# A change to a kernel

A Trainium2 kernel in Tile. Each change is traced through the code before it is run; then its result is given, and at the end why.

## The inputs

From the reference program:

~~~python
D_MODEL = 2048
BATCH = 1
SEQ = 256
DEPTH = 1
N_SUB = 3
D_FF = 5632
POOL_WINDOWS = (2, 4, 8, 16)
POOL_GROUPS = len(POOL_WINDOWS)
POOL_GROUP_W = D_MODEL // 8
POOL_W = POOL_GROUPS * POOL_GROUP_W
HEAD_DIM = 64
N_HEADS = 16
N_KV_HEADS = 2
GQA_GROUP = N_HEADS // N_KV_HEADS
WINDOW = 128
BLK = 128
NUM_BUCKETS = 32
MAX_EXACT = NUM_BUCKETS // 2
REL_MAX_DIST = 128
EPS = 1e-6
NEG_INF = -1e30
IN_SPLITS = (POOL_W, N_HEADS * HEAD_DIM, N_KV_HEADS * HEAD_DIM, N_KV_HEADS * HEAD_DIM, D_MODEL, D_MODEL)
IN_W = sum(IN_SPLITS)
kernel_name = "hybrid_pool_swa_gated_macaron_block"
_drawn_inputs = setup_inputs
def setup_inputs(seed: int = 0) -> dict:
    key = jax.random.key(seed)
    ks = jax.random.split(key, 24)
    L = DEPTH
    def dense(k, shape, fan_in):
        return jax.random.normal(k, shape, jnp.float32) * (fan_in ** -0.5)
    def gain(k, shape, s=0.05):
        return 1.0 + s * jax.random.normal(k, shape, jnp.float32)
    return {
        "x": jax.random.normal(ks[0], (BATCH, SEQ, D_MODEL), jnp.float32),
        "c": jax.random.normal(ks[1], (BATCH, D_MODEL), jnp.float32),
        "w_ada": dense(ks[2], (L, D_MODEL, 3 * N_SUB * D_MODEL), D_MODEL),
        "b_ada": 0.02 * jax.random.normal(ks[3], (L, 3 * N_SUB * D_MODEL), jnp.float32),
        "g_ffn1": gain(ks[4], (L, D_MODEL)),
        "w_ffn1_gu": dense(ks[5], (L, D_MODEL, 2 * D_FF), D_MODEL),
        "w_ffn1_down": dense(ks[6], (L, D_FF, D_MODEL), D_FF),
        "g_mix": gain(ks[7], (L, D_MODEL)),
        "w_in": dense(ks[8], (L, D_MODEL, IN_W), D_MODEL),
        "pool_mix": dense(ks[9], (L, POOL_GROUPS, POOL_GROUP_W, POOL_GROUP_W), POOL_GROUP_W),
        "pool_scale": gain(ks[10], (L, POOL_W), 0.1),
        "w_pool_up": dense(ks[11], (L, POOL_W, D_MODEL), POOL_W),
        "q_gain": gain(ks[12], (L, HEAD_DIM)),
        "k_gain": gain(ks[13], (L, HEAD_DIM)),
        "sinks": jax.random.normal(ks[14], (L, N_HEADS), jnp.float32),
        "rel_bias": 0.5 * jax.random.normal(ks[15], (NUM_BUCKETS, N_HEADS), jnp.float32),
        "w_attn_up": dense(ks[16], (L, N_HEADS * HEAD_DIM, D_MODEL), N_HEADS * HEAD_DIM),
        "w_o": dense(ks[17], (L, D_MODEL, D_MODEL), D_MODEL),
        "g_ffn2": gain(ks[18], (L, D_MODEL)),
        "w_ffn2_gu": dense(ks[19], (L, D_MODEL, 2 * D_FF), D_MODEL),
        "w_ffn2_down": dense(ks[20], (L, D_FF, D_MODEL), D_FF),
    }
def setup_inputs(seed=0):
    import zlib
    import numpy as np
    out = dict(_drawn_inputs(seed))
    spreads = {}
    factors = {'g_ffn1': 2.735,
     'g_mix': 3.112,
     'q_gain': 8.0,
     'k_gain': 8.0,
     'sinks': 21.376,
     'g_ffn2': 3.079}
    for name, (base, spread) in spreads.items():
        noise = np.random.default_rng([zlib.crc32(name.encode()), seed]).standard_normal(out[name].shape)
        drawn = base * np.exp(spread * noise) if base else spread * noise
        out[name] = __import__('jax').numpy.asarray(drawn.astype(out[name].dtype))
    for name, factor in factors.items():
        out[name] = (out[name] * factor).astype(out[name].dtype)
    return out
~~~

## The kernel

This version passes the check below. Parts that the changes do not touch are left out, as marked.

~~~python
from contextlib import ExitStack
import concourse.bass as bass
import concourse.tile as tile
from concourse import mybir
from concourse._compat import with_exitstack
from concourse.masks import make_identity
F32 = mybir.dt.float32
F32R = mybir.dt.float32r
BF16 = mybir.dt.bfloat16
AF = mybir.ActivationFunctionType
ALU = mybir.AluOpType
AX = mybir.AxisListType
P = 128
D = 2048
S = 256
T = S // P
DFF = 5632
KD = D // P
KF = DFF // P
NH, NKV, HD = 16, 2, 64
POOL_WINDOWS = (2, 4, 8, 16)
PW = 1024
GW = 256
EPS = 1e-6
NEG = -1e30
CW = 512
# ... lines 27 to 37 stand in the diff
                pool_mix, pool_scale, w_pool_up, q_gain, k_gain, sinks, rel_bias, w_attn_up,
                w_o, g_ffn2, w_ffn2_gu, w_ffn2_down, pool_w, onehot, out):
    nc = tc.nc
    pool = lambda name, bufs=1, **kw: ctx.enter_context(tc.tile_pool(name=name, bufs=bufs, **kw))
    const = pool("const")
    sb = pool("sb")
    ps = pool("ps", space=bass.MemoryType.PSUM)
    dram = pool("dram", space=bass.MemoryType.DRAM)
    uid = [0]
    def nm(s):
        uid[0] += 1
        return f"{s}_{uid[0]}"
    def t_(shape, tag, bufs=1, dt=F32):
        return sb.tile(list(shape), dt, tag=tag, bufs=bufs, name=nm(tag))
    cur, rr = [0], [0]
    def bank_at(i, shape):
        return ps.tile(list(shape), F32, tag=f"bank{i}", name=nm("bank"))
    def bank(shape=(P, CW)):
        rr[0] = (rr[0] + 1) % 4
        return bank_at((1 - cur[0]) * 4 + rr[0], shape)
    ident = const.tile([P, P], F32, name="ident")
    make_identity(nc, ident)
    ones_f = const.tile([P, P], F32, name="ones_f")
# ... lines 61 to 73 stand in the diff
        w = a.shape[1]
        hi = t_([P, w], "t2", T2, F32R)
        lo = t_([P, w], "t2", T2, F32R)
        nc.scalar.copy(hi, a)
        nc.vector.tensor_tensor(lo, a, hi.bitcast(F32), ALU.subtract)
# ... lines 79 to 85 stand in the diff
        m = mcol[:, j, k:k + n]
        nc.vector.tensor_reduce(m, d, AX.X, ALU.add)
        i, o = j // 3, j % 3
        bc = bcol[:, (2 * i + o) * KD + k:(2 * i + o) * KD + k + n]
        if o == 0:
            nc.vector.tensor_tensor(m, m, bc, ALU.add)
        else:
            nc.vector.scalar_tensor_tensor(out=m, in0=m, scalar=1.0, in1=bc, op0=ALU.add, op1=ALU.add)
            nc.vector.tensor_tensor(m, m, gcol[:, i * KD + k:i * KD + k + n], ALU.mult)
    def ada_item(j, c0, i, a):
        if i == 0:
            a.append(t_([P, SW], "acc", 2))
            if j % 3 == 2:
                nc.gpsimd.memset(a[0], 0.0)
                nc.sync.dma_start(a[0][0:1, :], b_ada[0:1, j * D + c0:j * D + c0 + SW])
        raw = t_([P, 2, SW], "raw", RAW)
        nc.sync.dma_start(raw, ada_v[:, 2 * i:2 * i + 2, j * D + c0:j * D + c0 + SW])
        for k in range(2):
            sc = cs[:, 2 * i + k:2 * i + k + 1]
            if i == k == 0 and j % 3 != 2:
                nc.vector.tensor_scalar_mul(a[0], raw[:, k, :], sc)
            else:
                nc.vector.scalar_tensor_tensor(out=a[0], in0=raw[:, k, :], scalar=sc, in1=a[0],
                                               op0=ALU.mult, op1=ALU.add)
        if i < 7:
# ... lines 111 to 130 stand in the diff
    class Set:
        def __init__(self, w, nk, cols, stat, flip=True):
            self.w, self.nk, self.stat = w, nk, stat
            c0, cw = self.cols = cols
            self.chunks = [(o, min(CW, cw - o)) for o in range(0, cw, CW)]
            if flip:
                cur[0] = 1 - cur[0]
            self.banks = [[bank_at(cur[0] * 4 + 2 * t + i, (P, w)) for i, (_, w) in enumerate(self.chunks)]
                          for t in range(T)]
        def load(self, k0, n):
            c0, cw = self.cols
# ... lines 142 to 148 stand in the diff
                wh, wl = wx[:, 0, :], wx[:, 1, :]
            else:
# ... lines 151 to 157 stand in the diff
            first, last = k == k0, k == (self.nk if k1 is None else k1) - 1
            sl = slice(t * P, (t + 1) * P)
            ch = [(i, slice(*self.chunks[i])) for i in range(len(self.chunks))]
            ch = [(i, slice(o.start, o.start + o.stop)) for i, o in ch if chunks is None or i in chunks]
            for i, o in ch:
                nc.tensor.matmul(self.banks[t][i], hi[:, sl], wh[:, o], start=first, stop=False)
            for i, o in ch:
                nc.tensor.matmul(self.banks[t][i], lo[:, sl], wh[:, o], start=False, stop=False)
            for i, o in ch:
                nc.tensor.matmul(self.banks[t][i], hi[:, sl], wl[:, o], start=False, stop=last)
        def step(self, k, raw_k, k0=0, k1=None):
            item = self.prep(k, raw_k)
            for t in range(T):
                self.mm(item, t, None, k0, k1)
    def run(s, hooks=None, k0=0, k1=None):
        grp = min(2 * SW // s.cols[1], 4)
        k1 = s.nk if k1 is None else k1
        for ka in range(k0, k1, grp):
            n = min(grp, k1 - ka)
            raw = s.load(ka, n)
            for k in range(n):
                s.step(ka + k, raw[:, k, :])
                if hooks and (ka + k) in hooks:
                    hooks[ka + k]()
            sidec[0] += sidec[1]
            while side and sidec[0] >= 1:
                sidec[0] -= 1
                side.pop(0)()
        return s.banks
    def pair_T(src, f0, dst_fn):
        b = bank()
        for f in range(2):
            for t in range(T):
                nc.tensor.transpose(b[:, (2 * f + t) * P:(2 * f + t + 1) * P], src(t, f0 + f), ident)
        dst_fn(f0, b)
    ssq = const.tile([P, T, 5], F32, name="ssq")
    nc.gpsimd.memset(ssq, 2 * EPS)
    st = const.tile([P, 8, T], F32, name="st")
    def sumsq(t, n):
        junk = t_([P, CW], "junk", 1, BF16)
        nc.scalar.activation(junk, x_sb[:, t, n * CW:(n + 1) * CW], AF.Square, scale=(D / 2) ** -0.5,
                             accum_out=ssq[:, t, n:n + 1])
    def rsqrt2(v2, s0, r0, a):
        nc.scalar.activation(s0, v2, AF.Sqrt, scale=0.5)
        nc.vector.reciprocal(r0, s0)
        if v2.shape[1] == 1:
            nc.vector.scalar_tensor_tensor(out=a, in0=v2, scalar=r0, in1=r0, op0=ALU.mult, op1=ALU.mult)
        else:
            nc.vector.tensor_tensor(a, r0, r0, ALU.mult)
            nc.vector.tensor_tensor(a, a, v2, ALU.mult)
        nc.vector.tensor_scalar(a, a, -0.25, 1.5, ALU.mult, ALU.add)
    def rstd(t):
        v2, s0, r0, a = (st[:, i, t:t + 1] for i in range(4))
        nc.vector.tensor_reduce(v2, ssq[:, t, :], AX.X, ALU.add)
        rsqrt2(v2, s0, r0, a)
    def scaled(n, t):
        xn = t_([P, CW], "t2", T2)
        nc.vector.tensor_scalar(xn, x_sb[:, t, n * CW:(n + 1) * CW], st[:, 2, t:t + 1], st[:, 3, t:t + 1],
                                ALU.mult, ALU.mult)
        return xn
    def h_T(xn):
        b = bank()
# ... lines 220 to 237 stand in the diff
            nc.vector.tensor_tensor(hl[e], h, hh[e].bitcast(F32), ALU.subtract)
    def h_tok(n, t, jb, hh, hl):
# ... lines 240 to 264 stand in the diff
                nc.vector.tensor_tensor(x_sb[:, t, cs_], x_sb[:, t, cs_], y, ALU.add)
                after(t, (c0 + i * CW) // CW)
    def sqrt_table():
        nc.scalar.activation(st[:, 6, 0:1], ssq[:, 1, 1:2], AF.Sqrt)
    def tail(s, c0, jgate, after):
        items = []
# ... lines 271 to 292 stand in the diff
        n = nxt(lambda k: (hh[:, k, :], hl[:, k, :]))
        items = []
# ... lines 295 to 310 stand in the diff
        run(n, {5: ht(2), 9: ht(3)}, TAIL)
        return n.banks, hh, hl
    def store_T(src, f0, n, actT):
        def dst(f, b):
            k = f0 // P + f
            nc.scalar.copy(actT[:, k:k + 2, :].rearrange("p a b -> p (a b)"), b)
        return [lambda f=f: pair_T(lambda t, f: src[:, t, f * P:(f + 1) * P], f, dst) for f in range(0, n // P, 2)]
    def silu_to(sg, g):
        for t in range(T):
            for i in range(len(g[0])):
                nc.scalar.activation(sg[:, t, i * CW:(i + 1) * CW], g[t][i], AF.Silu)
    def times(sg, u):
        for t in range(T):
            for i in range(len(u[0])):
                a = sg[:, t, i * CW:(i + 1) * CW]
                nc.vector.tensor_tensor(a, u[t][i], a, ALU.mult)
    def hook(fs):
        return {3: lambda: [f() for f in fs]} if fs else None
    def ffn(w_gu, w_down, hh, hl, actT, f0, pend, sg, g, jgate, after):
        stat = lambda k: (hh[:, k, :], hl[:, k, :])
        while f0 < DFF:
            fw = min(SW, DFF - f0)
            if sg is None:
                if g is None:
                    g = run(Set(w_gu, KD, (f0, fw), stat), hook(pend))
                    pend = []
                sg = t_([P, T, fw], "sg", 1)
                silu_to(sg, g)
                g = None
            times(sg, run(Set(w_gu, KD, (DFF + f0, fw), stat), hook(pend)))
# ... lines 341 to 385 stand in the diff
    bcol = const.tile([P, KB], F32, name="bcol")
    grow = t_([KG, P], "t2", T2)
    for i, g in enumerate((g_ffn1, g_mix, g_ffn2, pool_scale)):
        n = g.shape[1] // P
        nc.sync.dma_start(grow[i * KD:i * KD + n, :], g[0].rearrange("(k p) -> k p", p=P))
    brow = t_([KB, P], "t2", T2)
    for i in range(3):
        nc.sync.dma_start(brow[2 * KD * i:2 * KD * (i + 1), :],
                          b_ada[0, 3 * i * D:(3 * i + 2) * D].rearrange("(k p) -> k p", p=P))
    for col, row in ((gcol, grow), (bcol, brow)):
        n = row.shape[0]
        b = bank((P, n))
        nc.tensor.transpose(b, row, ident[:n, :n])
        nc.vector.tensor_copy(col, b)
    psc = gcol[:, 3 * KD:]
    for t in range(T):
# ... lines 402 to 407 stand in the diff
    part = [actT[:, a:a + 8, :].rearrange("p a b -> p (a b)").rearrange("p (t n) -> p t n", t=T)
# ... lines 409 to 428 stand in the diff
                        h_tok(n + 1, t, 0, hh, hl)
            for t in range(T):
                for c_ in range(2):
                    a = part[i][:, t, c_ * CW:(c_ + 1) * CW]
                    b = s.banks[t][c_]
                    if n == 0:
                        nc.scalar.copy(a, b)
                    else:
                        nc.vector.tensor_tensor(a, b, a, ALU.add)
                    if n == 3 and i % 2 == 0:
                        nc.scalar.activation(a, a, AF.Silu)
                    if n == 3 and i % 2 == 1:
# ... lines 441 to 447 stand in the diff
    rel = const.tile([NB + 1, NH], F32, name="rel")
    nc.gpsimd.memset(rel[NB:NB + 1, :], NEG)
    nc.sync.dma_start(rel[0:NB, :], rel_bias)
    oh = t_([NB + 1, TOE], "t2", T2)
    nc.sync.dma_start(oh, onehot)
    toe = dram.tile([NH, TOE], F32, name="toe")
    def toeplitz():
        bt = bank((P, TOE))
        nc.tensor.matmul(bt[:NH, :], rel, oh, start=True, stop=True)
        rt = t_([NH, TOE], "t2", T2)
        nc.vector.tensor_copy(rt, bt[:NH, :])
        nc.sync.dma_start(toe, rt)
    toeplitz()
    sink = const.tile([P, NH], F32, name="sink")
    nc.sync.dma_start(sink, sinks[0:1, :].to_broadcast([P, NH]))
    gq = const.tile([P, 2], F32, name="gq")
    for hf in range(2):
        nc.sync.dma_start(gq[hf * HD:(hf + 1) * HD, 0:1], q_gain[0].rearrange("(p o) -> p o", o=1))
        nc.sync.dma_start(gq[hf * HD:(hf + 1) * HD, 1:2], k_gain[0].rearrange("(p o) -> p o", o=1))
    nc.vector.tensor_scalar_mul(gq[:, 0:1], gq[:, 0:1], HD ** -0.5)
    flip = const.tile([P, P], F32, name="flip")
    nc.gpsimd.memset(flip, 0.0)
    nc.gpsimd.affine_select(out=flip, in_=flip, compare_op=ALU.not_equal, fill=1.0, base=-(P - 1),
                            pattern=[[1, P]], channel_multiplier=1)
    def carve(o, *shape):
        n = 1
        for s_ in shape:
            n *= s_
        assert o + n <= KF * S
        a = big[:, o:o + n]
        if len(shape) == 2:
            return a.rearrange("p (a b) -> p a b", b=shape[1])
        return a.rearrange("p (a b c) -> p a b c", b=shape[1], c=shape[2])
    def evac(banks, dst):
        for t in range(T):
            for i, b in enumerate(banks[t]):
                w = b.shape[1]
                nc.scalar.copy(dst[:, t, i * CW:i * CW + w], b)
    b, hh, hl = transition(s, SW, 2, 3, lambda stat: Set(WI, KD, (QO, PW), stat, flip=False))
    big = t_([P, KF * S], "big", 1)
    q_sb = carve(0, T, PW)
    mixT = carve(0, 8, S)
    attnT = carve(2048, 8, S)
    u_sb = carve(4096, T, PW)
    kv_sb = carve(6144, T, 256)
    qT = carve(6656, 8, S)
    kT = carve(8704, NKV, S)
    vR = carve(9216, T, P)
    lg = carve(9472, 4, TOE)
    poolw = carve(9472, 4, TOE)
# ... lines 498 to 504 stand in the diff
    qs = const.tile([P, 6, T, NQK], F32, name="qs")
    def qk_norm():
        for t in range(T):
            for o, src, h0, nh in ((0, q_sb, 0, 8), (CW, q_sb, 8, 8), (0, kv_sb, NH, NKV)):
                w = nh * HD
                sq = t_([P, w], "t2", T2)
                nc.vector.tensor_tensor(sq, src[:, t, o:o + w], src[:, t, o:o + w], ALU.mult)
                nc.vector.tensor_reduce(qs[:, 0, t, h0:h0 + nh], sq.rearrange("p (h d) -> p h d", d=HD), AX.X, ALU.add)
        nc.vector.tensor_scalar(qs[:, 1], qs[:, 0], 2.0 / HD, 2 * EPS, ALU.mult, ALU.add)
        rsqrt2(qs[:, 1], qs[:, 2], qs[:, 3], qs[:, 4])
        nc.vector.tensor_tensor(qs[:, 5], qs[:, 3], qs[:, 4], ALU.mult)
        for t in range(T):
            q3 = q_sb[:, t, :].rearrange("p (h d) -> p h d", d=HD)
            nc.vector.tensor_tensor(q3, q3, qs[:, 5, t, 0:NH].unsqueeze(2).to_broadcast([P, NH, HD]), ALU.mult)
            k3 = kv_sb[:, t, 0:P].rearrange("p (h d) -> p h d", d=HD)
            nc.vector.tensor_tensor(k3, k3, qs[:, 5, t, NH:NQK].unsqueeze(2).to_broadcast([P, NKV, HD]), ALU.mult)
        for a in range(0, 8, 2):
            def dst(f0, b):
                nc.scalar.activation(qT[:, f0:f0 + 2, :].rearrange("p a b -> p (a b)"), b, AF.Copy, scale=gq[:, 0:1])
            pair_T(lambda t, f: q_sb[:, t, f * P:(f + 1) * P], a, dst)
        b = bank()
# ... lines 526 to 532 stand in the diff
        nc.scalar.activation(kT.rearrange("p a b -> p (a b)"), b, AF.Copy, scale=gq[:, 1:2])
        b = bank((P, S))
        for t in range(T):
            nc.tensor.matmul(b[:, t * P:(t + 1) * P], flip, kv_sb[:, t, P:2 * P], start=True, stop=True)
        nc.scalar.copy(vR.rearrange("p a b -> p (a b)"), b)
    HB = 4
# ... lines 539 to 555 stand in the diff
            nc.vector.tensor_tensor(m[:, blk, :], m[:, blk, :], sink[:, h0:h0 + HB], ALU.max)
            nc.vector.tensor_tensor(es[:, blk, :], sink[:, h0:h0 + HB], m[:, blk, :], ALU.subtract)
        nc.vector.tensor_scalar_mul(ng, m, -1.0)
        nc.scalar.activation(es, es, AF.Exp)
        for i in range(HB):
            for blk, (a, e) in enumerate(((0, S), (S, TOE))):
                nc.scalar.activation(l[:, i, a:e], l[:, i, a:e], AF.Exp, bias=ng[:, blk, i:i + 1],
                                     accum_out=sm[:, blk, i:i + 1])
        nc.vector.tensor_tensor(dn, sm, es, ALU.add)
        nc.vector.reciprocal(rc, dn)
        for i in range(HB):
            for blk, (a, e) in enumerate(((0, S), (S, TOE))):
                nc.vector.tensor_scalar_mul(l[:, i, a:e], l[:, i, a:e], rc[:, blk, i:i + 1])
    def heads_out(h0):
        l, kv = lg, h0 // 8
        pT = t_([P, 3, HB, P], "sg", 1)
        for i in range(HB):
            b = bank((P, TOE))
            for g in range(3):
                nc.tensor.transpose(b[:, g * P:(g + 1) * P], l[:, i, g * P:(g + 1) * P], ident)
            nc.scalar.copy(pT[:, :, i, :], b.rearrange("p (g q) -> p g q", g=3))
        b1 = bank((P, 2, P))
        b0 = bank((P, 2, P))
        for hf in range(2):
            r = slice(hf * HD, (hf + 1) * HD)
            vs = slice(kv * HD, (kv + 1) * HD)
            nc.tensor.matmul(b1[r], vR[:, 1, vs], pT[:, 0, hf::2, :], start=True, stop=False)
            nc.tensor.matmul(b1[r], vR[:, 0, vs], pT[:, 1, hf::2, :], start=False, stop=True)
            nc.tensor.matmul(b0[r], vR[:, 0, vs], pT[:, 2, hf::2, :], start=True, stop=True)
        a = h0 // 2
        nc.vector.tensor_copy(attnT[:, a:a + 2, P:2 * P], b1)
        nc.vector.tensor_copy(attnT[:, a:a + 2, 0:P], b0)
    def pooling():
        pT_ = t_([P, 8, S], "sg", 1)
        for a in range(0, 8, 2):
            b = bank((P, 2, S))
            g = a // 2
            for f in range(2):
                lhs = lambda t: u_sb[:, t, (a + f) * P:(a + f + 1) * P]
                nc.tensor.matmul(b[:, f, :], lhs(0), poolw[:, g, 0:S], start=True, stop=False)
                nc.tensor.matmul(b[:, f, P:S], lhs(1), poolw[:, g, S:TOE], start=False, stop=True)
            nc.vector.tensor_copy(pT_[:, a:a + 2, :], b)
        pm = t_([P, 8, GW], "raw", RAW)
        nc.sync.dma_start(pm, pool_mix[0].rearrange("g (k p) d -> p (g k) d", p=P))
        for g in range(4):
            for dd in range(2):
                b = bank((P, S))
                for k in range(2):
                    nc.tensor.matmul(b, pm[:, 2 * g + k, dd * P:(dd + 1) * P], pT_[:, 2 * g + k, :],
                                     start=k == 0, stop=k == 1)
                a = 2 * g + dd
                nc.scalar.activation(mixT[:, a, :], b, AF.Copy, scale=psc[:, a:a + 1])
    evac(run(Set(WI, KD, (UO, PW), hstat), {6: qk_norm}), u_sb)
    def sig(banks, s):
        for t in range(T):
            for i in range(2):
                nc.scalar.activation(s[:, t, i * CW:(i + 1) * CW], banks[t][i], AF.Sigmoid)
        return s
    H = lambda f, h0: (lambda: f(h0))
    hk = {1: pooling, 3: H(heads, 0), 9: lambda: (heads_out(0), heads(4)), 15: H(heads_out, 4)}
    hk2 = {1: H(heads, 8), 7: lambda: (heads_out(8), heads(12)), 13: H(heads_out, 12)}
# ... lines 617 to 629 stand in the diff
                nc.vector.tensor_tensor(a, ya[t][i], a, ALU.mult)
                nc.vector.tensor_tensor(a, a, sa[:, t, i * CW:(i + 1) * CW], ALU.add)
        def tr(sgb=sgb, half_=half_):
            def dst(f, b):
                k = half_ * 8 + f
                nc.scalar.copy(mT[:, k:k + 2, :].rearrange("p a b -> p (a b)"), b)
# ... lines 636 to 651 stand in the diff
        pass
_INS = ['x', 'c', 'w_ada', 'b_ada', 'g_ffn1', 'w_ffn1_gu', 'w_ffn1_down', 'g_mix', 'w_in', 'pool_mix',
        'pool_scale', 'w_pool_up', 'q_gain', 'k_gain', 'sinks', 'rel_bias', 'w_attn_up', 'w_o',
        'g_ffn2', 'w_ffn2_gu', 'w_ffn2_down']
_OUTS = [((1, S, D), 'float32')]
def _shape_constants():
    import numpy as np
    pw = np.zeros((4, P, TOE), np.float32)
    for g, w in enumerate(POOL_WINDOWS):
        full = np.zeros((S, S), np.float64)
        for t in range(S):
            lo = max(t + 1 - w, 0)
            full[lo:t + 1, t] = 1.0 / min(t + 1, w)
            full[t, t] -= 1.0
        pw[g, :, 0:S] = full[0:P]
        pw[g, :, S:] = full[P:, P:]
    n = np.arange(TOE) - (P - 1)
    nf = np.maximum(n, 1).astype(np.float32)
    ex = NB // 2
    large = ex + (np.log(nf / ex) / np.log(128 / ex) * (NB - ex)).astype(np.int32)
    bucket = np.where(n < ex, n, np.minimum(large, NB - 1))
    oh = np.zeros((NB + 1, TOE), np.float32)
    for a in range(TOE):
        oh[bucket[a] if 0 <= n[a] < 128 else NB, a] = 1.0
    return pw, oh
def kernel(**inputs):
    import numpy as _np
    import concourse.bacc as _bacc
    import concourse.tile as _tile
    from concourse import mybir as _mybir
    from concourse.bass_utils import run_bass_kernel_spmd as _run
    nc = _bacc.Bacc("TRN2", target_bir_lowering=False, num_devices=1)
    arrays, args = {}, []
    for name in _INS:
        a = _np.ascontiguousarray(inputs[name])
        arrays[f"in_{name}_dram"] = a
        args.append(nc.dram_tensor(f"in_{name}_dram", a.shape, _mybir.dt.from_np(a.dtype), kind="ExternalInput").ap())
    for name, a in zip(("pool_w", "onehot"), _shape_constants()):
        arrays[f"const_{name}_dram"] = a
        args.append(nc.dram_tensor(f"const_{name}_dram", a.shape, _mybir.dt.from_np(a.dtype), kind="ExternalInput").ap())
    for i, (shape, dtype) in enumerate(_OUTS):
        dt = _mybir.dt.from_np(_np.dtype(dtype))
        args.append(nc.dram_tensor(f"out_{i}_dram", shape, dt, kind="ExternalOutput").ap())
# ... lines 695 to 698 left out
~~~

## The check

Each version is built for the chip and then run in the instruction-level simulator with its race detector on. The run must end, and the outputs must be finite and agree with the reference within bounds. A version can fail by a data race, a semaphore race, a deadlock, NaN or inf, wrong values, a read of memory that it has not written, or a refusal by the build. The simulator fills memory that was never written with NaN and refuses most reads of bytes that still belong to an earlier tile. Tile gives a tile its slot at its first write; tiles of one tag take their slots in the order in which the code first writes them, while other ready work may be reordered; a deadlock over slots is found when the kernel is built.

## Change 1, to the kernel above

~~~diff
--- before.py
+++ after.py
@@ -27,11 +27,9 @@
 SW = 1024
 NB = 32
 TOE = 384
-RAW = 5
-T2 = 4
+RAW = 6
+T2 = 3
 TAIL = 4
-KPE = 8
-XAT = 4
 NS = 6
 @with_exitstack
 def trunk_layer(ctx, tc, x, c, w_ada, b_ada, g_ffn1, w_ffn1_gu, w_ffn1_down, g_mix, w_in,
@@ -61,13 +59,13 @@
     nc.gpsimd.memset(ones_f, 1.0)
     ones = const.tile([P, P], F32R, name="ones")
     nc.vector.tensor_copy(ones, ones_f)
-    half = const.tile([P, P], F32R, name="half")
-    nc.vector.tensor_scalar_mul(half, ones_f, 0.5)
-    c_sb = const.tile([P, KD], F32, name="c_sb")
-    nc.sync.dma_start(c_sb, c[0].rearrange("(p k) -> p k", p=P))
+    c_row = t_([KD, P], "t2", T2)
+    nc.sync.dma_start(c_row, c[0].rearrange("(k p) -> k p", p=P))
+    cb = bank((P, KD))
+    nc.tensor.transpose(cb, c_row, ident[:KD, :KD])
     cs = const.tile([P, KD], F32, name="cs")
-    nc.scalar.activation(cs, c_sb, AF.Silu)
-    ada_v = w_ada[0].rearrange("(p k) n -> p k n", p=P)
+    nc.scalar.activation(cs, cb, AF.Silu)
+    ada_v = w_ada[0].rearrange("(k p) n -> p k n", p=P)
     mcol = const.tile([P, 9, KD], F32, name="mcol")
     gates = {}
     def acc_sum(b, a, lhs):
@@ -79,7 +77,7 @@
         nc.tensor.matmul(b, lhs, hi, start=True, stop=False)
         nc.tensor.matmul(b, lhs, lo, start=False, stop=True)
     def mod_col(j, b, c0):
-        k, n = c0 // P, CW // P
+        k, n = c0 // P, b.shape[1] // P
         d = t_([P, n, P], "t2", T2)
         nc.vector.tensor_tensor(d, b.rearrange("p (a q) -> p a q", a=n),
                                 ident.unsqueeze(1).to_broadcast([P, n, P]), ALU.mult)
@@ -111,20 +109,19 @@
             return
         for o in range(0, SW, CW):
             b = bank()
-            acc_sum(b, a[0][:, o:o + CW], half if j in (2, 8) else ones)
+            acc_sum(b, a[0][:, o:o + CW], ones)
             if j % 3 == 2:
                 if j not in gates:
                     gates[j] = t_([P, D], "gate", 1)
-                nc.scalar.copy(gates[j][:, c0 + o:c0 + o + CW], b)
+                nc.scalar.activation(gates[j][:, c0 + o:c0 + o + CW], b, AF.Copy, scale=1.0 if j == 5 else 0.5)
             else:
                 mod_col(j, b, c0 + o)
     side, sidec = [], [0, 0]
     def ada_side(js, rate):
         sidec[:] = [0, rate]
-        for j in js:
-            for c0 in range(0, D, SW):
-                a = []
-                side.extend(lambda j=j, c0=c0, i=i, a=a: ada_item(j, c0, i, a) for i in range(8))
+        for j, c0 in js:
+            a = []
+            side.extend(lambda j=j, c0=c0, i=i, a=a: ada_item(j, c0, i, a) for i in range(8))
     def flush():
         while side:
             side.pop(0)()
@@ -142,7 +139,7 @@
             raw = t_([P, n, cw], "raw", RAW)
             nc.sync.dma_start(raw, self.w[k0 * P:(k0 + n) * P, c0:c0 + cw].rearrange("(k p) n -> p k n", p=P))
             return raw
-        def prep(self, k, raw_k, extra=False):
+        def prep(self, k, raw_k, extra=False, fine=False):
             c0, cw = self.cols
             if extra:
                 wx = t_([P, 2, cw], "sg", 1, F32R)
@@ -151,7 +148,10 @@
                 wh = t_([P, cw], "wh", 3, F32R)
                 wl = t_([P, cw], "wl", 3, F32R)
             nc.scalar.copy(wh, raw_k)
-            nc.vector.tensor_tensor(wl, raw_k, wh.bitcast(F32), ALU.subtract)
+            step = CW if fine else cw
+            for o in range(0, cw, step):
+                e = slice(o, o + step)
+                nc.vector.tensor_tensor(wl[:, e], raw_k[:, e], wh[:, e].bitcast(F32), ALU.subtract)
             return k, wh, wl, self.stat(k)
         def mm(self, item, t, chunks=None, k0=0, k1=None):
             k, wh, wl, (hi, lo) = item
@@ -220,18 +220,19 @@
         for f in range(4):
             nc.tensor.transpose(b[:, f * P:(f + 1) * P], xn[:, f * P:(f + 1) * P], ident)
         return b
-    def h_mod(b, n, t, jb, hh, hl, fine=False):
+    def h_mod(b, n, t, jb, hh, hl, fine=False, fs=range(4)):
         h = t_([P, 4, P], "t2", T2)
-        ks = [(f, 4 * n + f) for f in range(4)]
+        ks = [(f, 4 * n + f) for f in fs]
         d = lambda k, w: (slice(None), slice(k, k + w), slice(t * P, (t + 1) * P))
         for f, k in ks:
             g_, b_, src = mcol[:, jb + 1, k:k + 1], mcol[:, jb, k:k + 1], b[:, f * P:(f + 1) * P]
+            if fine and t == 0 and f % 2 == 0:
+                nc.vector.tensor_scalar(h[:, f, :], src, g_, b_, ALU.mult, ALU.add)
+            else:
+                nc.scalar.activation(h[:, f, :], src, AF.Identity, scale=g_, bias=b_)
             if fine:
-                nc.vector.tensor_scalar(h[:, f, :], src, g_, b_, ALU.mult, ALU.add)
                 nc.scalar.copy(hh[d(k, 1)], h[:, f:f + 1, :])
                 nc.vector.tensor_tensor(hl[d(k, 1)], h[:, f:f + 1, :], hh[d(k, 1)].bitcast(F32), ALU.subtract)
-            else:
-                nc.scalar.activation(h[:, f, :], src, AF.Identity, scale=g_, bias=b_)
         if not fine:
             e = d(4 * n, 4)
             nc.scalar.copy(hh[e], h)
@@ -240,25 +241,28 @@
         h_mod(h_T(scaled(n, t)), n, t, jb, hh, hl)
     def new_h():
         return t_([P, KD, S], "hh", 1, F32R), t_([P, KD, S], "hl", 1, F32R)
-    def split_stat(src, alloc):
+    def split_stat(src, kept=None):
         cache = {}
+        def halves(hi, lo, k, n):
+            nc.scalar.copy(hi, src[:, k:k + n, :])
+            nc.vector.tensor_tensor(lo, src[:, k:k + n, :], hi.bitcast(F32), ALU.subtract)
+            return hi, lo
         def stat(k):
-            g = k // 2
-            if g not in cache:
-                cache.pop(g - 2, None)
-                n = min(2, src.shape[1] - 2 * g)
-                hi, lo = alloc()
-                nc.scalar.copy(hi[:, :n, :], src[:, 2 * g:2 * g + n, :])
-                nc.vector.tensor_tensor(lo[:, :n, :], src[:, 2 * g:2 * g + n, :], hi[:, :n, :].bitcast(F32), ALU.subtract)
-                cache[g] = (hi, lo)
-            hi, lo = cache[g]
-            return hi[:, k % 2, :], lo[:, k % 2, :]
+            ka = k - k % 2
+            c = cache if kept is None or not 4 <= k < 4 + KD else kept[2]
+            if ka not in c:
+                n = min(2, src.shape[1] - ka)
+                if c is cache:
+                    hl_ = [t_([P, 2, S], tag, 2, F32R)[:, :n, :] for tag in ("sh", "sl")]
+                else:
+                    hl_ = [a[:, ka - 4:ka - 2, :] for a in kept[:2]]
+                c[ka] = halves(*hl_, ka, n)
+            hi, lo = c[ka]
+            return hi[:, k - ka, :], lo[:, k - ka, :]
         return stat
-    def small_split():
-        return t_([P, 2, S], "sh", 2, F32R), t_([P, 2, S], "sl", 2, F32R)
-    def residual(banks, c0, jgate, after, toks=range(T)):
+    def residual(banks, c0, jgate, after, toks=range(T), chunks=range(2)):
         for t in toks:
-            for i in range(2):
+            for i in chunks:
                 cs_ = slice(c0 + i * CW, c0 + (i + 1) * CW)
                 y = t_([P, CW], "t2", T2)
                 nc.vector.tensor_tensor(y, banks[t][i], gates[jgate][:, cs_], ALU.mult)
@@ -271,22 +275,23 @@
         for ka in range(s.nk - TAIL, s.nk, 2):
             raw = s.load(ka, 2)
             for k in range(2):
-                items.append(s.prep(ka + k, raw[:, k, :], extra=len(items) == TAIL - 1))
+                items.append(s.prep(ka + k, raw[:, k, :], extra=len(items) == TAIL - 1, fine=True))
         for i in range(2):
             for it in items:
                 s.mm(it, 0, (i,))
         residual(s.banks, c0, jgate, after, (0,))
         yield
-        for it in items:
-            s.mm(it, 1)
+        for i in range(2):
+            for it in items:
+                s.mm(it, 1, (i,))
+        residual(s.banks, c0, jgate, after, (1,), (0,))
         yield
-        residual(s.banks, c0, jgate, after, (1,))
+        residual(s.banks, c0, jgate, after, (1,), (1,))
     def transition(s, c0, jgate, jb, nxt):
         tl = tail(s, c0, jgate, sumsq)
         next(tl)
         rstd(0)
         xn = scaled(0, 0)
-        xn2 = scaled(1, 0)
         next(tl)
         hh, hl = new_h()
         h_mod(h_T(xn), 0, 0, jb, hh, hl, True)
@@ -295,16 +300,16 @@
         for ka in range(0, TAIL, 2):
             raw = n.load(ka, 2)
             for k in range(2):
-                items.append(n.prep(ka + k, raw[:, k, :], extra=len(items) == TAIL - 1))
-        next(tl, None)
-        rstd(1)
-        xn = scaled(0, 1)
-        b2 = h_T(xn2)
+                items.append(n.prep(ka + k, raw[:, k, :], extra=len(items) == TAIL - 1, fine=True))
+            if ka == 0:
+                next(tl, None)
+                rstd(1)
+                xn = scaled(0, 1)
         for it in items:
             n.mm(it, 0)
         h_mod(h_T(xn), 0, 1, jb, hh, hl, True)
-        h_mod(b2, 1, 0, jb, hh, hl)
-        h_tok(1, 1, jb, hh, hl)
+        for t in range(T):
+            h_tok(1, t, jb, hh, hl)
         for it in items:
             n.mm(it, 1)
         ht = lambda m: (lambda: [h_tok(m, t, jb, hh, hl) for t in range(T)])
@@ -341,45 +346,42 @@
             pend = store_T(sg, f0, fw, actT)
             sg = None
             f0 += fw
-        s = Set(w_down, KF, (0, SW), split_stat(actT, small_split))
+        kept = (*new_h(), {})
+        s = Set(w_down, KF, (0, SW), split_stat(actT, kept))
         b = run(s, hook(pend))
         residual(b, 0, jgate, after)
         if jgate == 2:
             sqrt_table()
-        s = Set(w_down, KF, (SW, SW), split_stat(actT, small_split))
+        s = Set(w_down, KF, (SW, SW), split_stat(actT, kept))
         run(s, None, 0, KF - TAIL)
         flush()
         return s
     x_sb = const.tile([P, T, D], F32, name="x_sb")
-    def ada_block(n, kpe):
+    def ada_block(c0, w, shared):
         acc, banks = [], []
-        def f(i):
-            raw = t_([P, 2, 2, CW], "raw", RAW)
+        nk = SW // w
+        def f(k0):
+            raw = t_([P, nk, 2, w], "raw", RAW)
             for j in (1, 0):
-                o = j * D + n * CW
-                nc.sync.dma_start(raw[:, :, j, :], ada_v[:, 2 * i:2 * i + 2, o:o + CW])
-            if i == 0:
-                banks.extend(bank() for _ in range(2))
-                acc.append(t_([P, 2, CW], "acc", 2))
-            for k in range(2):
-                kk = 2 * i + k
-                sc = cs[:, kk:kk + 1]
-                if kk < kpe:
+                nc.sync.dma_start(raw[:, :, j, :], ada_v[:, k0:k0 + nk, j * D + c0:j * D + c0 + w])
+            if k0 == 0:
+                banks.extend(bank((P, w)) for _ in range(2))
+                acc.append(t_([P, 2, w], "acc", 2))
+            for kk in range(k0, k0 + nk):
+                sc, r = cs[:, kk:kk + 1], raw[:, kk - k0]
+                if shared and kk % 2 == 0:
                     for j in range(2):
-                        nc.tensor.matmul(banks[j], sc.to_broadcast([P, P]), raw[:, k, j, :], start=kk == 0, stop=False)
-                elif kk == kpe:
-                    nc.vector.tensor_scalar_mul(acc[0], raw[:, k], sc)
+                        nc.tensor.matmul(banks[j], sc.to_broadcast([P, P]), r[:, j, :], start=kk == 0, stop=False)
+                elif kk == (1 if shared else 0):
+                    nc.vector.tensor_scalar_mul(acc[0], r, sc)
                 else:
-                    nc.vector.scalar_tensor_tensor(out=acc[0], in0=raw[:, k], scalar=sc, in1=acc[0],
+                    nc.vector.scalar_tensor_tensor(out=acc[0], in0=r, scalar=sc, in1=acc[0],
                                                    op0=ALU.mult, op1=ALU.add)
-            if i == 7:
+            if k0 + nk == KD:
                 for j in (1, 0):
-                    nc.tensor.matmul(banks[j], ones_f, acc[0][:, j, :], start=kpe == 0, stop=True)
-                    mod_col(j, banks[j], n * CW)
-        return [lambda i=i: f(i) for i in range(8)]
-    first = ada_block(0, KPE)
-    for f in first[:XAT]:
-        f()
+                    nc.tensor.matmul(banks[j], ones_f, acc[0][:, j, :], start=not shared, stop=True)
+                    mod_col(j, banks[j], c0)
+        return [lambda k0=k0: f(k0) for k0 in range(0, KD, nk)]
     nc.sync.dma_start(x_sb, x[0].rearrange("(t p) d -> p t d", p=P))
     KG, KB = 3 * KD + PW // P, 6 * KD
     gcol = const.tile([P, KG], F32, name="gcol")
@@ -402,6 +404,8 @@
         for n in range(4):
             sumsq(t, n)
         rstd(t)
+    for f in ada_block(0, 256, True):
+        f()
     hh, hl = new_h()
     hstat = lambda k: (hh[:, k, :], hl[:, k, :])
     actT = t_([P, KF, S], "big", 1)
@@ -409,20 +413,24 @@
             for a in (20, 28, 36, 12, None, 4)[:NS] if a]
     part.insert(4, t_([P, T, SW], "sg", 1))
     cols = [(i // 2 * SW + i % 2 * DFF, SW) for i in range(NS)]
-    for f in first[XAT:]:
-        f()
+    xT = [h_T(scaled(0, t)) for t in range(T)]
     for t in range(T):
-        h_mod(h_T(scaled(0, t)), 0, t, 0, hh, hl, True)
+        h_mod(xT[t], 0, t, 0, hh, hl, True, (0, 1))
     for n in range(4):
-        nxt = ada_block(n + 1, 0) if n < 3 else []
+        nxt = ada_block((n + 1) * CW, CW, False) if n < 3 else []
         for i in range(NS):
             s = Set(w_ffn1_gu[0], KD, cols[i], hstat)
             for q in range(2):
                 k0 = 4 * n + 2 * q
+                if n == i == 0 and q == 1:
+                    for f in ada_block(256, 256, True):
+                        f()
+                    for t in range(T):
+                        h_mod(xT[t], 0, t, 0, hh, hl, True, (2, 3))
                 raw = s.load(k0, 2)
                 for k in range(2):
                     s.step(k0 + k, raw[:, k, :], 4 * n, 4 * n + 4)
-                if nxt:
+                if nxt and (n or i):
                     nxt.pop(0)()
                 if n < 3 and 2 * i + q == 8:
                     for t in range(T):
@@ -441,7 +449,7 @@
                         g = part[i - 1][:, t, c_ * CW:(c_ + 1) * CW]
                         nc.vector.tensor_tensor(g, a, g, ALU.mult)
     pend = sum((store_T(part[2 * i], i * SW, SW, actT) for i in range(NS // 2)), [])
-    ada_side([2, 4, 3, 7], 0.76)
+    ada_side([(j, c) for j in (2, 4, 3) for c in (0, SW)] + [(7, 0)], 0.74)
     s = ffn(w_ffn1_gu[0], w_ffn1_down[0], hh, hl, actT, NS // 2 * SW, pend, part[4] if NS == 5 else None, None, 2, sumsq)
     WI = w_in[0]
     QO, KO, UO, GA, GB = PW, PW + NH * HD, 0, PW + NH * HD + 2 * NKV * HD, PW + NH * HD + 2 * NKV * HD + D
@@ -498,7 +506,7 @@
     sa_ = carve(4096, T, SW)
     mT = carve(6144, KD, S)
     nc.sync.dma_start(poolw, pool_w.rearrange("g p n -> p g n"))
-    ada_side([5, 6], 0.42)
+    ada_side([(j, c) for j in (5, 6) for c in (0, SW)] + [(7, SW)], 0.56)
     evac(b, q_sb)
     evac(run(Set(WI, KD, (KO, 256), hstat)), kv_sb)
     NQK = NH + NKV
@@ -526,7 +534,7 @@
         for kv in range(NKV):
             for t in range(T):
                 o = kv * S + (T - 1 - t) * P
-                kd = t_([P, 2, HD], "kd", 2)
+                kd = t_([P, 2, HD], "t2", T2)
                 for r in range(2):
                     nc.vector.tensor_copy(kd[:, r, :], kv_sb[:, t, kv * HD:(kv + 1) * HD])
                 nc.tensor.matmul(b[:, o:o + P], kd.rearrange("p a b -> p (a b)"), flip, start=True, stop=True)
@@ -539,17 +547,18 @@
     am = const.tile([P, 8, 2, HB], F32, name="am")
     def heads(h0):
         l, kv = lg, h0 // 8
-        bias = t_([P, HB, S], "bias", 1)
-        nc.sync.dma_start(bias, bass.AP(tensor=toe[:].tensor, offset=toe[:].offset + h0 * TOE,
-                                        ap=[[1, P], [TOE, HB], [1, S]]))
+        bias = [t_([P, 2, S], "sh", 2) for _ in range(2)]
+        for i in range(2):
+            nc.sync.dma_start(bias[i], bass.AP(tensor=toe[:].tensor, offset=toe[:].offset + (h0 + 2 * i) * TOE,
+                                               ap=[[1, P], [TOE, 2], [1, S]]))
         for i in range(HB):
             h = h0 + i
             r = slice((h % 2) * HD, (h % 2 + 1) * HD)
             b = bank((P, TOE))
             nc.tensor.matmul(b[:, 0:S], qT[r, h // 2, P:2 * P], kT[r, kv, :], start=True, stop=True)
             nc.tensor.matmul(b[:, S:TOE], qT[r, h // 2, 0:P], kT[r, kv, P:2 * P], start=True, stop=True)
-            nc.vector.tensor_tensor(l[:, i, 0:S], b[:, 0:S], bias[:, i, :], ALU.add)
-            nc.vector.tensor_tensor(l[:, i, S:TOE], b[:, S:TOE], bias[:, i, 0:P], ALU.add)
+            nc.vector.tensor_tensor(l[:, i, 0:S], b[:, 0:S], bias[i // 2][:, i % 2, :], ALU.add)
+            nc.vector.tensor_tensor(l[:, i, S:TOE], b[:, S:TOE], bias[i // 2][:, i % 2, 0:P], ALU.add)
         m, ng, sm, es, rc, dn = (am[:, i] for i in range(6))
         for blk, (a, e) in enumerate(((0, S), (S, TOE))):
             nc.vector.tensor_reduce(m[:, blk, :], l[:, :, a:e], AX.X, ALU.max)
@@ -617,13 +626,13 @@
     for half_ in range(2):
         c0 = half_ * SW
         sa = sig(run(Set(WI, KD, (GA + c0, SW), hstat), hk), sa_)
-        yp = run(Set(w_pool_up[0], 8, (c0, SW), split_stat(mixT, small_split)))
+        yp = run(Set(w_pool_up[0], 8, (c0, SW), split_stat(mixT)))
         for t in range(T):
             for i in range(2):
                 a = sa[:, t, i * CW:(i + 1) * CW]
                 nc.vector.tensor_tensor(a, yp[t][i], a, ALU.mult)
         sgb = sig(run(Set(WI, KD, (GB + c0, SW), hstat), hk2 if half_ == 0 else None), t_([P, T, SW], "sg", 1))
-        ya = run(Set(w_attn_up[0], 8, (c0, SW), split_stat(attnT, small_split)))
+        ya = run(Set(w_attn_up[0], 8, (c0, SW), split_stat(attnT)))
         for t in range(T):
             for i in range(2):
                 a = sgb[:, t, i * CW:(i + 1) * CW]
@@ -636,16 +645,16 @@
             for f in range(0, 8, 2):
                 pair_T(lambda t, f: sgb[:, t, f * P:(f + 1) * P], f, dst)
         hk = {3: tr}
-    residual(run(Set(w_o[0], KD, (0, SW), split_stat(mT, small_split)), hk), 0, 5, sumsq)
+    residual(run(Set(w_o[0], KD, (0, SW), split_stat(mT)), hk), 0, 5, sumsq)
     sqrt_table()
-    s = Set(w_o[0], KD, (SW, SW), split_stat(mT, small_split))
+    s = Set(w_o[0], KD, (SW, SW), split_stat(mT))
     run(s, None, 0, KD - TAIL)
     flush()
     ov = out[0].rearrange("(t p) d -> p t d", p=P)
     def store(t, n):
         nc.sync.dma_start(ov[:, t, n * CW:(n + 1) * CW], x_sb[:, t, n * CW:(n + 1) * CW])
     g, hh, hl = transition(s, SW, 5, 6, lambda stat: Set(w_ffn2_gu[0], KD, (0, SW), stat, flip=False))
-    ada_side([8], 0.15)
+    ada_side([(8, 0), (8, SW)], 0.15)
     actT = t_([P, KF, S], "big", 1)
     s = ffn(w_ffn2_gu[0], w_ffn2_down[0], hh, hl, actT, 0, [], None, g, 8, store)
     for _ in tail(s, SW, 8, store):
~~~

### Trace

1. The diff, hunk by hunk.
   - Constants: `RAW` 5→6, `T2` 4→3; `KPE`, `XAT` removed.
   - Start-up: `c_row` (tag `t2`) is transposed into `cb`; `ada_v` becomes `(k p)`; `half` and `c_sb` are gone.
   - `mod_col`: `n` follows the bank width.
   - `ada_item`: the gate half moves into an `AF.Copy` scale; `ada_side` takes `(j, c0)` pairs.
   - `prep`: `fine` splits the `wl` subtraction.
   - `h_mod`: `fs` subset, engine choice changed.
   - `split_stat`: pairs in `sh`/`sl`, or kept in `hh`/`hl`.
   - `residual`, `tail`, `transition`: per-chunk order; `xn2`, `b2` removed.
   - `ffn`: `kept = (*new_h(), {})`.
   - `ada_block(c0, w, shared)`: column width variable; two blocks of 256, then blocks of 512.
   - Main ffn1 loop: `xT` banks, a second 256 block at `n == i == 0, q == 1`, pops gated by `(n or i)`.
   - `qk_norm`: `kd` on `t2`; `heads`: two `bias` tiles on `sh`; callers follow.

2. `c_row` is [16, 128]: `nc.tensor.transpose(cb, c_row, ident[:KD, :KD])` gives [128, 16] in PSUM, and ScalarE reads it. Column k holds c[k·128+p], which matches `"(k p) n -> p k n"`. The pairing closes.

3. Gate scale: the old `half` applied to j = 2 and 8. The new `scale=1.0 if j == 5 else 0.5` runs only under `j % 3 == 2`, so j = 2, 8 get 0.5 and j = 5 gets 1. Equal. For j = 7, `(7, 0)` is queued in the first side list and `(7, SW)` in the second; `flush()` drains each before `transition` of its phase. Both are written before ffn2 uses `mcol[:, 7]`.

4. `split_stat` with `kept`: for k = 0, ka = 0 goes to `cache` (`sh`, `sl`). For k = 4, ka − 4 = 0 gives `a[:, 0:2, :]`; for k = 19, ka = 18 gives `14:16`, the end of the 16-row tile. For k = 20 the cache is used again. The second down `Set` finds ka 4 to 18 in `kept[2]`. The last `pend` writes actT rows 40 to 43 at k = 3, before their read. The old `hh`, `hl` are last read by the gate/up runs before `kept` is first written, and `transition` calls `new_h()` after k = 19 of the second run. No slot cycle appears.

5. `heads`: `bias[i // 2][:, i % 2, :]` with offset `(h0 + 2 * i) * TOE`. For h0 = 12, i = 1 the last element is 14·384 + 127 + 384 + 255 = 6142, within 16·384 = 6144. Two `sh` slots hold two tiles, and the earlier users are the finished down or up runs. Closed.

6. T2 = 3: `acc_sum` uses `hi`, `lo`, then `mod_col` uses `d`; the first two are released by the matmuls. `grow` and `brow` follow `c_row`, making three. In `transition`, `xn` is held while `residual` allocates `y` in turn, which leaves room for one more. No four-tile hold is visible.

7. Can `xT` deadlock against the first `Set`? Bank calls so far: `cb` rr 1, gcol 2, bcol 3, the first `ada_block` 0 and 1, then `xT` 2 and 3. With `cur` = 0 these are banks 6 and 7. The first `Set` flips `cur` to 1 and takes 4 to 7, so its t = 1 banks are 6 and 7. Its k = 0, t = 1 matmuls must wait until `h_mod(xT[t], ..., (2, 3))` has read both.
   That `h_mod` needs mcol columns 2 and 3 from `ada_block(256, 256, True)`, which uses banks 0 and 1, a second `acc` slot and four `raw` tiles. None of these depends on a t = 1 matmul: `prep` of k = 0 and 1 fits the three `wh`/`wl` slots, and `hh` rows 2 and 3 are disjoint from rows 0 and 1. The later work is ready and may be moved ahead of the blocked matmuls. It closes provided that reordering happens; a residual risk remains.

8. Where do mcol columns come from in the main loop? `ada_block(0, 256, True)` calls `mod_col(j, banks[j], 0)`: n = 256 // 128 = 2, columns 0 and 1. `ada_block(256, ...)` writes columns 2 and 3. For n = 0, `nxt = ada_block(512, 512, False)`: nk = 1024 // 512 = 2, so `range(0, 16, 2)` gives 8 items. Only the item with `k0 + nk == KD`, k0 = 14, the eighth, calls `mod_col`, writing columns 4 to 7 of j = 0 and 1.

9. Are all eight popped before `h_tok`? The guard is now `if nxt and (n or i): nxt.pop(0)()`. With n = 0:
   - i = 0: q = 0 and q = 1, no pop.
   - i = 1: pops 1, 2 (2i+q = 2, 3).
   - i = 2: pops 3, 4. i = 3: pops 5, 6.
   - i = 4, q = 0: pop 7, 2i+q = 8.
   - i = 4, q = 1: pop 8, 2i+q = 9.

   The next lines are the unchanged `if n < 3 and 2 * i + q == 8:` and `h_tok(n + 1, t, 0, hh, hl)`. At 2i+q = 8 only seven items have been issued. For the old guard, pops fell on 0 to 7 and all eight came before.

10. What does `h_tok(1, t, 0, ...)` read? In `h_mod`, `ks` is k = 4 to 7, and `mcol[:, jb + 1, k:k + 1]`, `mcol[:, jb, k:k + 1]` are the scale and bias of `AF.Identity`. `mcol` is a `const` tile. Columns 4 to 7 of j = 0 and 1 have no other writer: the two 256 blocks reach column 3, and `ada_side` writes j = 2 and up. The semaphores Tile adds order accesses as the code gives them, so the later `mod_col` write is held behind this read; it cannot come first.

11. Effect: the scale and bias are bytes never written, which the simulator fills with NaN. ScalarE computes func(scale·in + bias) by the Trainium skill's ScalarE page, so h is NaN, then `hh` and `hl` rows 4 to 7. The n = 1 pass multiplies them into all the gate and up banks. For n = 1 and 2 the guard is always true, so pops fall on 0 to 7 and only the first step is faulty; that is enough.

12. Remaining: `fine` subtraction with cw = 1024 makes slices 0:512 and 512:1024, exact. In `tail`, the t = 1 chunks read banks after their last matmul. `kd` [P, 2, 64] on `t2` is short-lived.

13. Ranking: the missed eighth pop is certain on every schedule, since the code order itself puts the read before the write. The bank hold of step 7 is only a possible deadlock. The race detector has nothing to report, because the accesses are ordered. The first sign forecast is NaN from the unwritten mcol columns; the same fault could be labelled as a read of unwritten memory.

Verdict before the run: it produces NaN or inf (chance of passing: 4 in 100).

### Result

The version read memory that it had not written, or went out of bounds.

~~~text
RuntimeError: Attempt to read data for sbuf tensor mcol_81 (id: 11) accessed memory that's uninitialized
~~~

## Trying a fix

Steps 9 and 10 found it: `mcol_81` is the const tile `mcol`, read when `h_tok` runs at `2 * i + q == 8` with seven items popped. The eighth pop falls at 9, so the repair must place that read after it, keeping the delayed start of the pops.

~~~diff
--- before.py
+++ after.py
@@ -433,5 +433,5 @@
                 if nxt and (n or i):
                     nxt.pop(0)()
-                if n < 3 and 2 * i + q == 8:
+                if n < 3 and 2 * i + q == 9:
                     for t in range(T):
                         h_tok(n + 1, t, 0, hh, hl)
~~~

At count 9 of n = 0 the eighth pop stands before the `h_tok` calls, so columns 4 to 7 are written; for n = 1 and 2 all pops end at 7. The new risk is a slot cycle: the last ada matmuls may wait for the evacuation of the i = 4 banks. That evacuation needs only matmuls already issued and no `t2` tile, so it should clear. A hidden value fault elsewhere remains possible. Chance of passing: 87 in 100.

The patched version passed the check.

The run confirms that moving the read to count 9 clears the refusal, and that no slot deadlock followed; the patched version was not run on a chip. It cures the fault and keeps the pops delayed. It gives up a little: for n = 1 and 2 the `h_tok` calls also come one step later, though their pops end at 7. The guard could instead have let the pops start at `q == 1` of i = 0, which by count puts the eighth pop at 8, just before the read; that version was not built or run.

## Why change 1 failed

A write must stand in the code before the read that needs it, since Tile orders accesses as the code gives them; the code order and the message show this. Before the change, `if nxt:` let the pops start at the first step, so the writing item always preceded `h_tok`. A chip would be harmed too: ScalarE would apply whatever bytes lay there as scale and bias, giving wrong values (not run).

The trace in hindsight. The cause was right, but the predicted symptom was not. Steps 8 to 10 decided it, and the recount agrees with them.

Step 11 is not borne out in "so h is NaN", nor step 13 in "The first sign forecast is NaN": the simulator refused the read itself, so no NaN was reported. Step 13's last clause allowed for this label.

Step 7's bank arithmetic holds. It rested on assumed reordering; the patched version was built and passed with those lines, so that deadlock doubt is settled for this build. Step 6's slot count was by inspection; the same pass closes it for the built program. Step 5 is incomplete in "the earlier users are the finished down or up runs": for `heads(4)` and `heads(12)` the earlier users of the two `sh` slots are the bias tiles of `heads(0)` and `heads(8)`. The patched version has the same lines, so its conclusion stands.

To carry over. When a change skips early trips of a loop that doles out a list of work items, recount which trip issues the last item, the one that writes the result, against the fixed trip at which that result is read.
